# A change to a kernel

A Trainium2 kernel in Tile for eight cores. Each change is traced through the code before it is run; then its result is given, and at the end why.

## The inputs

From the reference program:

~~~python
D_MODEL = 2048
BATCH = 1
SEQ = 1024
DEPTH = 2
GRID_W = 64
CTX_LEN = 256
HEAD_DIM = 128
HALF_DIM = HEAD_DIM // 2
AXIS_FREQS = HEAD_DIM // 4
ROPE_THETA = 10000.0
N_HEADS_A = 8
N_KV_A = 2
N_HEADS_B = 8
N_KV_B = 2
G_A = N_HEADS_A // N_KV_A
G_B = N_HEADS_B // N_KV_B
Q_BLOCK = 128
WINDOW = 128
BAND = Q_BLOCK + 2 * WINDOW
ATTN_SCALE = HEAD_DIM ** -0.5
NEG_INF = -1e30
Q_W = (N_HEADS_A + N_HEADS_B) * HEAD_DIM
KV_A_W = N_KV_A * HEAD_DIM
KV_B_W = N_KV_B * HEAD_DIM
KV_W = 2 * KV_A_W + 2 * KV_B_W
ATTN_WIDTH = Q_W
EVEN_IN = Q_W + KV_W + ATTN_WIDTH
POOL_WIDTH = D_MODEL
POOL_SIZES = (2, 4, 8, 16)
N_POOL_GROUPS = len(POOL_SIZES)
POOL_GROUP = POOL_WIDTH // N_POOL_GROUPS
ODD_IN = 2 * POOL_WIDTH
EPS = 1e-6
N_EVEN = (DEPTH + 1) // 2
N_ODD = DEPTH // 2
kernel_name = 'hybrid_dit_gqa_window_pool_prefix'
_drawn_inputs = setup_float32
def setup_float32(seed: int = 0) -> dict:
    key = jax.random.key(0)
    ks = jax.random.split(key, 24)
    f32 = jnp.float32
    def nrm(k, shape, s):
        return jax.random.normal(k, shape, f32) * s
    return {
        'x': nrm(ks[0], (BATCH, SEQ, D_MODEL), 1.0),
        'c': nrm(ks[1], (BATCH, D_MODEL), 1.0),
        'ctx': nrm(ks[2], (BATCH, CTX_LEN, D_MODEL), 1.0),
        'c_ctx': nrm(ks[3], (D_MODEL,), 1.0),
        'ev_mod_w': nrm(ks[4], (N_EVEN, D_MODEL, 3 * D_MODEL), 0.5 * D_MODEL ** -0.5),
        'ev_mod_b': nrm(ks[5], (N_EVEN, 3 * D_MODEL), 0.02),
        'ev_pre_g': 1.0 + nrm(ks[6], (N_EVEN, D_MODEL), 0.05),
        'ev_post_g': 1.0 + nrm(ks[7], (N_EVEN, D_MODEL), 0.05),
        'ev_w_in': nrm(ks[8], (N_EVEN, D_MODEL, EVEN_IN), D_MODEL ** -0.5),
        'ev_q_norm': 1.0 + nrm(ks[9], (N_EVEN, HEAD_DIM), 0.05),
        'ev_k_norm': 1.0 + nrm(ks[10], (N_EVEN, HEAD_DIM), 0.05),
        'ev_sink': nrm(ks[11], (N_EVEN, N_HEADS_B), 0.5),
        'ev_w_out': nrm(ks[12], (N_EVEN, ATTN_WIDTH, D_MODEL), ATTN_WIDTH ** -0.5),
        'od_mod_w': nrm(ks[13], (N_ODD, D_MODEL, 3 * D_MODEL), 0.5 * D_MODEL ** -0.5),
        'od_mod_b': nrm(ks[14], (N_ODD, 3 * D_MODEL), 0.02),
        'od_pre_g': 1.0 + nrm(ks[15], (N_ODD, D_MODEL), 0.05),
        'od_post_g': 1.0 + nrm(ks[16], (N_ODD, D_MODEL), 0.05),
        'od_w_in': nrm(ks[17], (N_ODD, D_MODEL, ODD_IN), D_MODEL ** -0.5),
        'od_pool_w': nrm(ks[18], (N_ODD, N_POOL_GROUPS, POOL_GROUP, POOL_GROUP), POOL_GROUP ** -0.5),
        'od_pool_scale': 1.0 + nrm(ks[19], (N_ODD, POOL_WIDTH), 0.1),
        'od_w_out': nrm(ks[20], (N_ODD, POOL_WIDTH, D_MODEL), POOL_WIDTH ** -0.5),
    }
def setup_float32(seed=0):
    import zlib
    import numpy as np
    out = dict(_drawn_inputs(seed))
    spreads = {}
    factors = {'ev_pre_g': 3.188,
     'ev_post_g': 3.586,
     'ev_q_norm': 8.0,
     'ev_k_norm': 8.0,
     'ev_sink': 64.0,
     'od_mod_b': 2.739,
     'od_pre_g': 2.758,
     'od_post_g': 3.972}
    for name, (base, spread) in spreads.items():
        noise = np.random.default_rng([zlib.crc32(name.encode()), seed]).standard_normal(out[name].shape)
        drawn = base * np.exp(spread * noise) if base else spread * noise
        out[name] = __import__('jax').numpy.asarray(drawn.astype(out[name].dtype))
    for name, factor in factors.items():
        out[name] = (out[name] * factor).astype(out[name].dtype)
    return out
def setup_inputs():
    return {k: jnp.asarray(v).astype(jnp.bfloat16) for k, v in setup_float32(0).items()}
~~~

## The kernel

This version passes the check below. Parts that the changes do not touch are left out, as marked.

~~~python
from contextlib import ExitStack
import numpy as np
import ml_dtypes
from concourse import bass, mybir
from concourse.libnrt import (
    PhysicalAddress,
    get_dma_mask_from_physical,
    logical_to_physical_core_id,
)
F32 = mybir.dt.float32
F16 = mybir.dt.float16
BF = mybir.dt.bfloat16
ACTF = mybir.ActivationFunctionType
# ... lines 14 to 17 left out
EPS = 1e-6
SCALE = 128.0 ** -0.5
D = 2048
KT = 16
# ... lines 22 to 24 left out
def input_shard_spec():
    rows = ("core_a", "core_b")
# ... lines 27 to 60 left out
def _pool_consts():
    main = np.zeros((8, 128, 2, 2, 256), np.float32)
    halo = np.zeros((8, 16, 2, 256), np.float32)
# ... lines 64 to 78 left out
def _peer(arm, r):
    src = int(arm) % 128
    dst = logical_to_physical_core_id(arm.logical - arm.logical % 8 + r, arm.node_id_4)
# ... lines 82 to 87 left out
def kernel(tc, ins, outs):
    nc = tc.nc
    pe, act, dve, pool, sp = nc.tensor, nc.scalar, nc.vector, nc.gpsimd, nc.sync
# ... lines 91 to 93 left out
    c_rope = nc.inline_tensor(_rope_consts(), name="c_rope")
# ... lines 95 to 102 left out
    with es:
# ... lines 104 to 108 left out
        cst = es.enter_context(tc.sbuf_pool(name="cst", bufs=1))
        wp = es.enter_context(tc.sbuf_pool(name="wp", bufs=6))
        sb = es.enter_context(tc.sbuf_pool(name="sb", bufs=1))
        wk = es.enter_context(tc.sbuf_pool(name="wk", bufs=2))
# ... lines 113 to 119 left out
        ro = [sb.tile([128, D], F16, name=f"ro{r}") for r in range(2)]
        halo = sb.tile([16, 1024], F16, name="halo")
        cc = es.enter_context(tc.collective(
            replica_groups=groups,
            shared_outs=[m1g[:], m2g[:], kvx[:], ro[0][:], ro[1][:], halo[:], fin[:, :]],
# ... lines 125 to 127 left out
        s_o, s_f = cc.sems[4:11], cc.sems[11:15]
        x1 = [sb.tile([128, D], F16, name=f"x1_{r}") for r in range(2)]
        hh = sb.tile([128, 2, KT * 128], F16, name="hh")
        po = sb.tile([128, D], F16, name="po")
        gpg = sb.tile([128, D], F16, name="gpg")
        def send(dst, src, sem, rid, pnc, mask_):
            cc.remote_dma(dst, src, remote_sem=sem, pid=pnc, routing_id=rid, dma_engine_mask=mask_)
# ... lines 135 to 140 stand in the diff
            return wp.tile(list(shape), BF, name="w", tag="w")
        def const(name, src, shape, dt, eng=pool):
            t = cst.tile(shape, dt, name=name)
# ... lines 144 to 155 stand in the diff
        pool.dma_start(out=pg[0:16, :], in_=ins["ev_pre_g"][0, :].rearrange("(k p) -> k p", p=128))
# ... lines 157 to 164 stand in the diff
        cc_ = pid % 2
        ppid = pool.partition_id()
        mb = cst.tile([1, 2, 3, 256], BF, name="mb")
        wm1 = wtile()
        m1v = wm1[:].rearrange("p k (g n) -> p k g n", g=2)
        for i, nm in enumerate(("ev_mod_b", "od_mod_b")):
            sp.dma_start(
                out=mb[0:1, i, :, :],
# ... lines 173 to 186 stand in the diff
        dve.memset(nhalf[:], -0.5)
        dve.memset(postb[:], 1.0)
        ones = cst.tile([1, 128], BF, name="ones")
        dve.memset(ones[:], 1.0)
        def rstd_of(ssq, n, width):
            ms = sm.tile([128, 8], F32, name="ms", tag="ms")
            dve.tensor_scalar(ms[:, :width], ssq, 1.0 / n, EPS, ALU.mult, ALU.add)
            rs = sm.tile([128, 8], F32, name="rs", tag="rs")
            pool.tensor_tensor(rs[:, :width], ms[:, :width], nhalf[:, :width], ALU.pow)
            return rs
        e3 = ExitStack()
        mmp = e3.enter_context(tc.psum_pool(name="mm1", bufs=5))
        tpp = e3.enter_context(tc.psum_pool(name="tp1", bufs=3))
        def mm():
            return mmp.tile([128, 512], F32, name="mm", tag="mm")
        def tp(dt=F16):
            return tpp.tile([128, 2048 // mybir.dt.size(dt)], dt, name="tp", tag="mm")
# ... lines 204 to 207 left out
        xT = e0p.tile([128, KT, 320], F16, name="xT")
        ssx = cst.tile([128, 4], F32, name="ssx")
        dve.memset(ssx[:], 1.0)
        gm = mm()
        warm = mm()
        def heat(n):
            for _ in range(n):
                pe.matmul(warm[:], po[:, 0:128], hot, start=True, stop=True)
        def gemv(ks):
            for k in ks:
                for g in range(4):
# ... lines 219 to 235 stand in the diff
                act.activation(x1[0][:rows, cols], src[:rows, cols], ACTF.Square, accum_out=acc)
            else:
                dve.scalar_tensor_tensor(x1[1][:rows, cols], src[:rows, cols], 1.0, src[:rows, cols], ALU.mult, ALU.mult,
                                         accum_out=acc)
        heat(16)
        act.activation(th[:], cv[:], ACTF.Tanh, scale=0.5)
        dve.scalar_tensor_tensor(sl[:], th[:], 1.0, cv[:], ALU.add, ALU.mult)
# ... lines 243 to 278 stand in the diff
        holds = []
        def hold():
            n = len(holds)
            holds.append(n)
            pool.memset(mark[0:1, n:n + 1], 0.0)
            sp.dma_start(out=gate[0:1, n + 1:n + 2], in_=mark[0:1, n:n + 1])
        win = ins["ev_w_in"]
        paced = []
        def load(dst, src, pace=PACE):
            paced.append(sp.dma_start(out=dst, in_=src))
            if len(paced) > pace:
                tc.add_manual_dep(paced[-1].ins, paced[-1 - pace].ins.name, DEP, reason="pace")
        def load_part(t, w, base, stride, hs=range(4)):
            for h in hs:
                load(t[:, h * 4:(h + 1) * 4, :],
                     w[0, :, bass.ds(cc_ * stride + base, 512)].rearrange(
                         "(k p) n -> p k n", p=128)[:, h * 4:(h + 1) * 4, :])
            return t
        def load_cols(w, base, stride):
            return load_part(wtile(), w, base, stride)
        wqa = wtile()
# ... lines 300 to 306 stand in the diff
                load(wkv[:, h * 4:(h + 1) * 4, u * 128:(u + 1) * 128],
                     win[0, :, bass.ds(cc_ * 128 + (2048 + u * 256), 128)].rearrange(
                         "(k p) n -> p k n", p=128)[:, h * 4:(h + 1) * 4, :], 5)
        wqb = load_cols(win, 1024, 512)
        mask = cst.tile([128, 2, 256], BF, name="mask")
        sp.dma_start(out=mask[:], in_=c_mask[bass.ds(pid, 1), :, :, :].rearrange("o p r n -> p (o r) n"))
        wza = wtile()
        load_part(wza, win, 3072, 512, range(0, 2))
        def load_rows(src):
            t = wtile((128, 4, D))
            for k in range(4):
                load(t[:, k, :], src.rearrange("(k p) n -> p k n", p=128)[:, k, :])
# ... lines 319 to 323 left out
        shT = cst.tile([128, 2, 16], F32, name="shT")
        scT = cst.tile([128, 2, 16], F32, name="scT")
        for b in range(2):
            dve.scalar_tensor_tensor(
                scT[:].rearrange("p v (r b) -> p v r b", b=2)[:, :, :, b], mtv[:, b, :, :, 1], 1.0,
# ... lines 329 to 349 stand in the diff
                dve.scalar_tensor_tensor(s_t[:, r, 0, 0:64], rope[:, r, 1, 0:64], scale, g[:, 64:128], ALU.mult, ALU.mult)
# ... lines 351 to 356 stand in the diff
            kv = kvp[r]
            rk = sm.tile([128, 2], F32, name="rk", tag="rk")
            dve.memset(rk[:], 1.0)
            jk = wk.tile([128, D], BF, name="jk", tag="jk", bufs=1)
            ssq = sm.tile([128, 1], F32, name="ssq", tag="ssq")
            act.activation(jk[:, 0:128], kv[:, 0:128], ACTF.Square, accum_out=ssq[:])
            ms = sm.tile([128, 8], F32, name="ms", tag="ms")
            dve.tensor_scalar(ms[:, 0:1], ssq[:], 1.0 / 128, EPS, ALU.mult, ALU.add)
            pool.tensor_tensor(rk[:, 0:1], ms[:, 0:1], nhalf[:, 0:1], ALU.pow)
            kview = kv[:].rearrange("p (a b n) -> p a b n", a=2, b=2)[:, :, 0, :]
            t1 = kw.tile([128, 4, 128], F16, name="t1", tag="t1")
            t2 = kw.tile([128, 4, 128], F16, name="t2", tag="t2")
            dve.tensor_tensor(t1[:, 0:2, :], kview, tkc[:, r, :, :], ALU.mult)
            dve.tensor_tensor(t2[:, 0:2, 0:64], kview[:, :, 64:128], tks[:, r, :, 0:64], ALU.mult)
            dve.tensor_tensor(t2[:, 0:2, 64:128], kview[:, :, 0:64], tks[:, r, :, 64:128], ALU.mult)
            act.copy(ra[:, 0, r * 256 + 128:r * 256 + 256], kv[:, 128:256])
            act.copy(sb2[r][:, 128:256], kv[:, 384:512])
            dve.tensor_tensor(t1[:, 0:2, :], t1[:, 0:2, :], t2[:, 0:2, :], ALU.add)
            rot = kw.tile([128, 4, 128], F16, name="rot", tag="rot")
            dve.tensor_tensor(rot[:, 0:2, :], t1[:, 0:2, :], rk[:].unsqueeze(2).to_broadcast([128, 2, 128]), ALU.mult)
            return rot
        def k_ctx():
            kv = kvp[2]
            act.copy(ra[:, 0, 640:768], kv[:, 128:256])
            jk = wk.tile([128, D], BF, name="jk", tag="jk", bufs=1)
            ssq = sm.tile([128, 1], F32, name="ssq", tag="ssq")
            act.activation(jk[0:64, 0:128], kv[0:64, 0:128], ACTF.Square, accum_out=ssq[0:64, :])
            ms = sm.tile([128, 8], F32, name="ms", tag="ms")
            rs = sm.tile([128, 8], F32, name="rs", tag="rs")
            dve.tensor_scalar(ms[0:64, 0:1], ssq[0:64, :], 1.0 / 128, EPS, ALU.mult, ALU.add)
            pool.tensor_tensor(rs[0:64, 0:1], ms[0:64, 0:1], nhalf[0:64, 0:1], ALU.pow)
            rot = wk.tile([128, 128], F16, name="dg", tag="dg")
# ... lines 389 to 400 stand in the diff
                jk = wk.tile([128, D], BF, name="jk", tag="jk", bufs=1)
                ssq4 = sm.tile([128, 4], F32, name="ssq4", tag="ssq4")
                for h in range(4):
                    act.activation(jk[:, h * 128:(h + 1) * 128], qv[:, h, :], ACTF.Square, accum_out=ssq4[:, h:h + 1])
                ms = sm.tile([128, 8], F32, name="ms", tag="ms")
                dve.tensor_scalar(ms[:, 0:4], ssq4[:], 1.0 / 128, EPS, ALU.mult, ALU.add)
                pool.tensor_tensor(rsq[:, r, :], ms[:, 0:4], nhalf[:, 0:4], ALU.pow)
            t1 = kw.tile([128, 4, 128], F16, name="t1", tag="t1")
            t2 = kw.tile([128, 4, 128], F16, name="t2", tag="t2")
            tC, tS = tqc[:, r, br:br + 1, :], tqs[:, r, br:br + 1, :]
            dve.tensor_tensor(t1[:], qv, tC.to_broadcast([128, 4, 128]), ALU.mult)
# ... lines 412 to 416 left out
        def q_flip(rot, br, r):
# ... lines 418 to 420 left out
            act.copy(qT[:, br, r, :, :], t[:, 0:512].rearrange("p (h n) -> p h n", h=4))
        zs = sb.tile([128, 8, 256], F16, name="zs")
        def z_mm(z, blocks, x):
            for col, w, h in blocks:
                for k in range(KT):
                    pe.matmul(z[:, col * 128:(col + 1) * 128], w[:, k, h * 128:(h + 1) * 128], x(k),
                              start=(k == 0), stop=(k == KT - 1))
        def z_act(z, n):
            t = wk.tile([128, 512], F16, name="tz", tag="tz")
            act.activation(t[:, 0:n], z[:, 0:n], ACTF.Tanh, scale=0.5)
            return t
# ... lines 432 to 451 stand in the diff
        for r in range(2):
            for a in range(2):
                pe.transpose(ktp[:, (r * 2 + a) * 128:(r * 2 + a + 1) * 128], k_rots[r][:, a, :], i16[:])
        pe.transpose(ktp[:, 512:640], k_rots[2][:], i16[:])
        ktv = ktp[:, 0:512].rearrange("p (r a n) -> p r a n", r=2, a=2)
        dve.tensor_copy(ra[:, 0, 0:512].rearrange("p (r b n) -> p r b n", r=2, b=2)[:, :, 0, :], ktv[:, :, 0, :])
        act.copy(sb2[0][:, 0:128], ktv[:, 0, 1, :])
        act.copy(sb2[1][:, 0:128], ktv[:, 1, 1, :])
# ... lines 460 to 476 left out
        for pair in ((("ev_mod_w", 2), ("od_mod_w", 0)), (("od_mod_w", 1), ("od_mod_w", 2))):
            t = wtile()
            tv = t[:].rearrange("p k (g n) -> p k g n", g=2)
            for g, (nm, third) in enumerate(pair):
                for h in range(2):
                    load(tv[:, h * 8:(h + 1) * 8, g, :],
                         ins[nm][0, :, bass.ds(pid * 256 + third * 2048, 256)].rearrange(
                             "(p k) n -> p k n", p=128)[:, h * 8:(h + 1) * 8, :])
            wm2.append(tv)
        sp.dma_start(out=postb[0::4, :], in_=ins["ev_post_g"][0, :].rearrange("(r n) -> r n", r=8))
        sp.dma_start(out=postb[3::4, :], in_=ins["od_post_g"][0, :].rearrange("(r n) -> r n", r=8))
        wi = ins["od_w_in"]
        wu = [load_cols(wi, g * 512, 1024) for g in range(2)]
        wz1 = [load_cols(wi, 2048 + g * 512, 1024) for g in range(2)]
        q_flip(rots[0], 0, 0)
        q_flip(rots[1], 0, 1)
        rot = q_rope(qb[0], 1, 0)
# ... lines 494 to 500 stand in the diff
        z_out(z_act(z, 512), z, 512, zs[:, 0:4, 0:128])
        rvc = sb.tile([128, 2, 256], F16, name="rvc")
        rav = kvx[:].rearrange("p (b q) n -> p b q n", q=2)
        for br in range(2):
            for q in range(2):
                pool.tensor_copy(rvc[64 * q:64 * q + 64, :, br * 128:(br + 1) * 128], rav[64 * br:64 * br + 64, :, q, 896:1024])
# ... lines 507 to 515 stand in the diff
            q = qT[:, 0, r, h, :]
            for jj in range(2):
                pe.matmul(S[:, jj * 512:(jj + 1) * 512], q,
                          ra[:, 2 * jj:2 * jj + 2, 0:512].rearrange("p j (b n) -> p j b n", b=2)[:, :, :, 0:128],
# ... lines 520 to 523 left out
            S = sbp.tile([128, 1024], F32, name="SB", tag="SB")
# ... lines 525 to 532 left out
        def neg_max(S, scale=None):
# ... lines 534 to 538 left out
        def exp(S, nm, n, tag, scale=1.0):
# ... lines 540 to 543 left out
        def normalise(P, sm_, n):
            ri = sm.tile([128, 1], F32, name="ri", tag="ri")
            dve.reciprocal(ri[:], sm_[:])
            dve.tensor_scalar(P[:, 0:n], P[:, 0:n], ri[:, 0:1], None, ALU.mult)
        def pv(r, PT):
            vA = [ra[:, b // 2, (b % 2) * 256 + 128:(b % 2) * 256 + 256] for b in range(8)] + [rvc[:, b, 0:128] for b in range(2)]
            vB = [rb_[r][:, 128:256], sb2[1 - r][:, 128:256], rvc[:, 0, 128:256], rvc[:, 1, 128:256], sb2[r][:, 128:256]]
            o = mm()
            for base, vs in ((0, vA), (10, vB)):
                col = slice(0, 128) if base == 0 else slice(128, 256)
# ... lines 554 to 563 stand in the diff
            for arm in tc.SwitchCoreId([POOL], n=128):
                rid, pnc, m = _peer(arm, (arm.logical % 8) ^ 1)
                send(ro[r][:, cols], src[:, cols], sem, rid, pnc, m)
            cc.wait_inc(sem, 16, acquire=[ro[r][:, cols]], expected_ns=3000)
        def gemv2():
            gm = mm()
            for k in range(KT):
                for g in range(4):
                    pe.matmul(gm[32 * g:32 * g + 32, 0:256], cs[:, k, 0:32], wm2[g // 2][:, k, g % 2, :],
                              start=(k == 0), stop=False, tile_position=(0, 32 * g))
# ... lines 574 to 591 left out
        def modulation2():
# ... lines 593 to 597 left out
            dve.scalar_tensor_tensor(
                sc1[:].rearrange("p (r b) -> p b r", b=2), mtv[:, :, :, 2], 1.0,
                pgT[:, 16:32].rearrange("p (r b) -> p b r", b=2), ALU.add, ALU.mult)
            dve.tensor_tensor(gp[:], m2g[:], postb[:], ALU.mult)
        def sum_squares(x, n, acc, eng):
            if eng is act:
                jk = wk.tile([128, D], BF, name="jk", tag="jk", bufs=1)
                act.activation(jk[:, 0:n], x, ACTF.Square, accum_out=acc)
# ... lines 606 to 618 stand in the diff
            x, w = x1[r], D // n
            ssq = sm.tile([128, 4], F32, name="ssqo", tag="ssqo")
            for i in range(n):
                c = slice(i * w, (i + 1) * w)
                dve.tensor_tensor(x[:, c], x[:, c], gpg[:, c], ALU.mult)
                dve.tensor_scalar(x[:, c], x[:, c], rs[:, 0:1], None, ALU.mult)
                dve.tensor_tensor(x[:, c], x[:, c], xb[r][:, c], ALU.add)
                jk = wk.tile([128, D], BF, name="jk", tag="jk", bufs=1)
                act.activation(jk[:, 0:w], x[:, c], ACTF.Square, accum_out=ssq[:, i:i + 1])
            dve.reduce_sum(ssq[:, 0:1], ssq[:, 0:n], AX.X)
# ... lines 629 to 633 left out
        def flip2(r, dg):
            for k0 in range(0, KT, 4):
# ... lines 636 to 638 left out
                for k in range(4):
                    kk = k0 + k
                    if k0 % 8:
                        act.activation(hv[:, r, kk, :], t[:, k * 128:(k + 1) * 128], ACTF.Identity,
                                       scale=sc1[:, kk:kk + 1], bias=sh1[:, kk:kk + 1])
# ... lines 644 to 657 left out
        for i in range(-1, 8):
# ... lines 659 to 699 left out
            if more:
                normalise(PA, sA, 1280)
                PB, sB = exp(SB[:, 0:641], nB, 641, "PB")
                if zjob is not None:
                    z_mm(z, [(1, wz, h0 + 1)], hx)
                    zt = z_act(z, 256)
                normalise(PB, sB, 640)
                if zjob is not None:
                    z0 = h0 + 4 * zbr
# ... lines 709 to 714 stand in the diff
            if i == 4:
                po_n(0)
                po_n(1)
            if i == 5:
# ... lines 719 to 725 stand in the diff
        lp = es.enter_context(tc.sbuf_pool(name="lp", bufs=1, reuse_waits="tile"))
        mmp = es.enter_context(tc.psum_pool(name="mm2", bufs=8, reuse_waits="tile"))
        u = lp.tile([128, 2, 1024], F16, name="u", tag="u")
        zs1 = lp.tile([128, 8, 256], F16, name="zs1")
        def u_block(r, g):
            p = mm()
            for k in range(KT):
                pe.matmul(p[:], hv[:, r, k, :], wu[g][:, k, :], start=(k == 0), stop=(k == KT - 1))
            (act.copy if g else dve.tensor_copy)(u[:, r, g * 512:(g + 1) * 512], p[:])
# ... lines 735 to 741 stand in the diff
        dve.tensor_copy(po[:, 512:1024], p3[1][:])
        act.copy(po[:, 1024:1536], p3[2][:])
        flip2(0, dg_e)
        po_3 = out_mm(zs, wo, 1, 3)
        act.copy(po[:, 1536:2048], po_3[:])
        swap(1, 1, po)
        sp.dma_start(out=gate16[0:1, 0:1], in_=ro[1][0:1, 0:1])
        bt = lp.tile([128, 2, 2, 256], F16, name="bt")
        sp.dma_start(out=bt[:], in_=c_bt[bass.ds(pid, 1), :, :, :, :].rearrange("o p g r n -> p (o g) r n"))
        bth = lp.tile([16, 2, 256], F16, name="bth")
        sp.dma_start(out=bth[:], in_=c_bth[bass.ds(pid, 1), :, :, :].rearrange("o p g n -> p (o g) n"))
        plw = lp.tile([128, 2, 4, 512], BF, name="plw")
        for g in range(2):
# ... lines 755 to 761 stand in the diff
        z = mm()
        z_blocks(0, 1, z, range(0, 2))
        flip2(1, dg_o)
        z_blocks(0, 1, z, range(2, 4))
        u_block(1, 0)
        u_block(1, 1)
        for arm in tc.SwitchCoreId([POOL], n=128):
            me = arm.logical % 8
            j, c = me // 2, me % 2
            rid, pnc, m = _peer(arm, 2 * ((j + 1) % 4) + c)
            send(halo[0:8, :], u[120:128, 1, :], s_u, rid, pnc, _take(m, 8))
# ... lines 773 to 804 stand in the diff
            g, w = po1[r], D // 4
            for i in (2 * half, 2 * half + 1):
                c = slice(i * w, (i + 1) * w)
                dve.tensor_tensor(g[:, c], g[:, c], ro[r][:, c], ALU.add)
                sum_squares(g[:, c], w, ssq[:, i:i + 1], engines[i % 2])
        def half_gate(r, half):
            c = slice(half * 1024, (half + 1) * 1024)
            dve.tensor_tensor(po1[r][:, c], po1[r][:, c], gpg[:, c], ALU.mult)
        def rms(ssq):
            dve.reduce_sum(ssq[:, 0:1], ssq[:, 0:4], AX.X)
            return rstd_of(ssq[:, 0:1], D, 1)
# ... lines 816 to 826 left out
        def store(r, lo, n, sem):
            for arm in tc.SwitchCoreId([POOL, SP], n=128):
                if arm.logical % 8 == 0:
                    f = fin[r * 512:(r + 1) * 512, :].rearrange("(j p) (c n) -> j p c n", p=128, c=2)
                    o = out[0, :, :].rearrange("(j r p) (c n) -> r j p c n", r=2, p=128, c=2)[r]
                    sp.dma_start(out=o[0, :, 0, lo:lo + n], in_=x2[r][:, lo:lo + n])
                    cc.wait_inc(sem, 56, acquire=[f[:, :, :, lo:lo + n]])
                    sp.dma_start(out=o[:, :, 1, lo:lo + n], in_=f[:, :, 1, lo:lo + n])
                    sp.dma_start(out=o[1:4, :, 0, lo:lo + n], in_=f[1:4, :, 0, lo:lo + n])
        x2 = [lp.tile([128, D // 2], BF, name=f"x2_{r}", tag=("u", "x2")[r]) for r in range(2)]
        ssf = [sm.tile([128, 4], F32, name="ssf", tag="ssf") for _ in range(2)]
# ... lines 838 to 849 stand in the diff
        out_n(0, 2, dve.tensor_copy)
        out_n(0, 3, act.copy)
        swap(3, 0, po1[0], halves[1])
        half_sum(0, 0, ssf[0])
# ... lines 854 to 866 stand in the diff
        out_n(1, 2, act.copy)
        half_sum(1, 0, ssf[1])
        half_gate(1, 0)
# ... lines 870 to 881 stand in the diff
        for q in range(2):
            x2_piece(1, q * 512, 512, rs)
            give(1, q * 512, 512, s_f[1 + q])
            store(1, q * 512, 512, s_f[1 + q])
        order.close()
~~~

## The check

Each version is built for the chip and then run in the instruction-level simulator with its race detector on. The run must end, and the outputs must be finite and agree with the reference within bounds. A version can fail by a data race, a semaphore race, a deadlock, NaN or inf, wrong values, a read of memory that it has not written, or a refusal by the build. The simulator fills memory that was never written with NaN and refuses most reads of bytes that still belong to an earlier tile. Tile gives a tile its slot at its first write; tiles of one tag take their slots in the order in which the code first writes them, while other ready work may be reordered; a deadlock over slots is found when the kernel is built. The race detector takes semaphore waits and drains, with what follows from them, as order. Queue order serves between TensorE's matmuls and transposes, except in the row-tile case below; on another engine it does not order a compute instruction's write after an earlier compute instruction's read, whatever the distance. It also counts as data races, when nothing orders them, two engines on one PSUM bank and 32-partition quadrant, reads included; two matmuls from different row tiles of one tiling mode into one bank and quadrant; and two Pool instructions in which different Q7 cores both read or both write the same 16 partitions, the cores being counted from each operand's start partition. A wait on an engine's compute instruction covers its earlier compute instructions. Most reads of SBUF or PSUM bytes last written under another tensor's name are refused, padding included.

## Change 1, to the kernel above

~~~diff
--- before.py
+++ after.py
@@ -135,6 +135,9 @@
         e1 = ExitStack()
         ep = e1.enter_context(tc.sbuf_pool(name="ep", bufs=1))
         hT = ep.tile([128, KT, 320], F16, name="hT")
+        e2 = ExitStack()
+        kp = e2.enter_context(tc.sbuf_pool(name="kp", bufs=1, reuse_waits="tile"))
+        tkc, tks, tqc, tqs = (kp.tile([128, 2, 2, 128], F32, name=n) for n in ("tkc", "tks", "tqc", "tqs"))
         e0 = ExitStack()
         e0p = e0.enter_context(tc.sbuf_pool(name="e0p", bufs=1))
         def wtile(shape=(128, KT, 512)):
@@ -144,12 +147,10 @@
             eng.dma_start(out=t[:], in_=src)
             return t
         xb = [sb.tile([128, D], BF, name=f"xb{r}") for r in range(2)]
-        cx = e0p.tile([64, D], BF, name="cx")
         cv = cst.tile([128, 2, KT], BF, name="cv")
         sp.dma_start(out=cv[:, 0, :], in_=ins["c"][0, :].rearrange("(p k) -> p k", p=128))
         sp.dma_start(out=cv[:, 1, :], in_=ins["c_ctx"][:].rearrange("(p k) -> p k", p=128))
         sp.dma_start(out=xb[0][:], in_=ins["x"][0, 0:128, :])
-        sp.dma_start(out=cx[:], in_=ins["ctx"][0, :, :])
         i16 = const("i16", c_i16[:, :], [128, 128], F16)
         i32 = const("i32", c_i32[:, :], [32, 32], F32)
         pg = cst.tile([40, 128], BF, name="pg")
@@ -157,8 +158,6 @@
         pool.dma_start(out=pg[16:32, :], in_=ins["od_pre_g"][0, :].rearrange("(k p) -> k p", p=128))
         pool.dma_start(out=pg[32:40, :], in_=ins["od_pool_scale"][0, :].rearrange("(k p) -> k p", p=128))
         ibf = const("ibf", c_ibf[:, :], [128, 128], BF)
-        gq = const("gq", ins["ev_q_norm"][0:1, :].to_broadcast([128, 128]), [128, 128], BF)
-        gk = const("gk", ins["ev_k_norm"][0:1, :].to_broadcast([128, 128]), [128, 128], BF)
         snk = cst.tile([1, 4], BF, name="snk")
         postb = cst.tile([32, 256], BF, name="postb")
         pid = sp.partition_id()
@@ -173,14 +172,13 @@
                 in_=ins[nm][0:1, :].rearrange("o (g n) -> o g n", g=3)[:, :, bass.ds(pid * 256, 256)],
             )
         for h in range(4):
-            if h == 3:
-                sp.dma_start(out=xb[1][:], in_=ins["x"][0, 128:256, :])
             for g in range(2):
                 sp.dma_start(
                     out=m1v[:, h * 4:(h + 1) * 4, g, :],
                     in_=ins["ev_mod_w"][0, :, bass.ds(pid * 256 + g * 2048, 256)].rearrange(
                         "(p k) n -> p k n", p=128)[:, h * 4:(h + 1) * 4, :],
                 )
+        sp.dma_start(out=xb[1][:], in_=ins["x"][0, 128:256, :])
         nhalf = cst.tile([128, 8], F32, name="nhalf")
         hot = po[:, 0:512]
         dve.memset(hot, 0.0)
@@ -219,17 +217,13 @@
                     v, third = g // 2, g % 2
                     pe.matmul(gm[32 * g:32 * g + 32, 0:256], cs[:, k, 32 * v:32 * v + 32], wm1[:, k, third * 256:(third + 1) * 256],
                               start=False, stop=(k == KT - 1), tile_position=(0, 32 * g))
-        def xhat(src, rows, r, rs, cols=slice(0, D)):
-            xh = hh[:, r % 2, :]
-            dve.tensor_scalar(xh[:rows, cols], src[:rows, cols], rs[:rows, 0:1], None, ALU.mult)
-            return xh
         def flip(xh, rows, r):
             for k0 in range(0, KT, 8):
                 t = tp()
                 tv = t[:].rearrange("p (k r) -> p k r", k=8)
                 for k in range(8):
                     pe.transpose(tv[:, k, :rows], xh[:rows, (k0 + k) * 128:(k0 + k + 1) * 128], i16[:rows, :rows])
-                e = act.copy if (k0 == 0) else dve.tensor_copy
+                e = act.copy if (k0 == 0 or r == 1) else dve.tensor_copy
                 e(xT[:, k0:k0 + 8, r * 128:r * 128 + rows], tv[:, :, :rows])
         def square(src, rows, cols, acc, eng):
             if eng is act:
@@ -243,36 +237,34 @@
         dve.tensor_scalar(cs[:, :, 0::32].rearrange("p k v -> p v k"), sl[:], 0.5, None, ALU.mult)
         for g in range(4):
             pe.matmul(gm[32 * g:32 * g + 32, 0:256], ones[0:1, 0:32], mb[0:1, 0, g % 2, :], start=True, stop=False, tile_position=(0, 32 * g))
-        square(xb[0], 128, slice(0, D), ssx[:, 0:1], act)
-        square(cx, 64, slice(0, D), ssx[:64, 2:3], dve)
+        square(xb[0], 128, slice(0, 1024), ssx[:, 0:1], act)
+        square(xb[0], 128, slice(1024, D), ssx[:, 1:2], dve)
+        dve.tensor_tensor(ssx[:, 0:1], ssx[:, 0:1], ssx[:, 1:2], ALU.add)
         rs_o = rstd_of(ssx[:, 0:1], D, 1)
-        xh_o = xhat(xb[0], 128, 0, rs_o)
-        rs_c = rstd_of(ssx[:, 2:3], D, 1)
-        xh_c = xhat(cx, 64, 1, rs_c)
+        dve.tensor_scalar(hh[:, 0, :], xb[0][:], rs_o[:, 0:1], None, ALU.mult)
         gemv(range(0, 4))
-        flip(xh_o, 128, 0)
+        flip(hh[:, 0, :], 128, 0)
         gemv(range(4, 8))
-        flip(xh_c, 64, 2)
         pgt = tp(BF)
         pe.transpose(pgt[:, 0:40], pg[:], ibf[0:40, 0:40])
         pgT = cst.tile([128, 40], F32, name="pgT")
         dve.tensor_copy(pgT[:], pgt[:, 0:40])
         psh = cst.tile([128, 8], F32, name="psh")
         dve.tensor_scalar(psh[:], pgT[:, 32:40], 0.5, None, ALU.mult)
-        square(xb[1], 128, slice(0, 1024), ssx[:, 1:2], act)
-        square(xb[1], 128, slice(1024, D), ssx[:, 3:4], dve)
-        dve.tensor_tensor(ssx[:, 1:2], ssx[:, 1:2], ssx[:, 3:4], ALU.add)
-        rs_p = rstd_of(ssx[:, 1:2], D, 1)
-        xh_p = xhat(xb[1], 128, 1, rs_p)
+        heat(2)
         gemv(range(8, 12))
-        heat(4)
+        heat(3)
         gemv(range(12, 16))
-        m1 = e0p.tile([128, 256], F32, name="m1")
+        m1 = wk.tile([128, 256], F32, name="m1", tag="jd", bufs=1)
         act.copy(m1[:], gm[:, 0:256])
         i1 = cc.remote_dma_broadcast_einops(m1g[:], m1[0::32, :], remote_sem=s_m1, repeat="R p c -> S (R p) c")
         cc.wait_inc(s_m1, i1, acquire=[m1g[:]], expected_ns=2500)
-        flip(xh_p, 128, 1)
-        heat(3)
+        heat(8)
+        square(xb[1], 128, slice(0, 1024), ssx[:, 2:3], act)
+        square(xb[1], 128, slice(1024, D), ssx[:, 3:4], dve)
+        dve.tensor_tensor(ssx[:, 2:3], ssx[:, 2:3], ssx[:, 3:4], ALU.add)
+        rs_p = rstd_of(ssx[:, 2:3], D, 1)
+        act.activation(hh[:, 1, :], xb[1][:], ACTF.Identity, scale=rs_p[:, 0:1])
         gate = cst.tile([1, 8], F32, name="gate")
         gate16 = cst.tile([1, 8], F16, name="gate16")
         mark = cst.tile([1, 8], F32, name="mark")
@@ -300,7 +292,13 @@
         load_part(wqa, win, 0, 512, range(0, 1))
         sp.dma_start(out=gate[0:1, 0:1], in_=m1g[0:1, 0:1])
         sp.dma_start(out=snk[:], in_=ins["ev_sink"][0:1, :])
+        gq = const("gq", ins["ev_q_norm"][0:1, :].to_broadcast([128, 128]), [128, 128], BF)
+        gk = const("gk", ins["ev_k_norm"][0:1, :].to_broadcast([128, 128]), [128, 128], BF)
+        rope = wk.tile([128, 2, 2, 128], F32, name="rope", tag="jd", bufs=1)
+        pool.dma_start(out=rope[:], in_=c_rope[bass.ds(ppid, 1), :, :, :, :].rearrange("o p r s n -> p (o r) s n"))
         load_part(wqa, win, 0, 512, range(1, 4))
+        cx = wk.tile([128, D], BF, name="cx", tag="jk", bufs=1)
+        sp.dma_start(out=cx[0:64, :], in_=ins["ctx"][0, :, :])
         wkv = wtile()
         for h in range(4):
             for u in range(4):
@@ -329,21 +327,30 @@
                 pgT[:, 0:16].rearrange("p (o r b) -> p o r b", o=1, b=2)[:, :, :, b].to_broadcast([128, 2, 8]),
                 ALU.add, ALU.mult)
             dve.tensor_copy(shT[:].rearrange("p v (r b) -> p v r b", b=2)[:, :, :, b], mtv[:, b, :, :, 0])
+        def q_mm(br, r, q=None, ks=range(KT)):
+            w = (wqa, wqb)[br]
+            q = mm() if q is None else q
+            for k in ks:
+                pe.matmul(q[:], hT[:, k, r * 128:(r + 1) * 128], w[:, k, :], start=(k == 0), stop=(k == KT - 1))
+            return q
+        def h_row(k, r, eng):
+            rows = slice(r * 128, (r + 1) * 128)
+            if eng is act:
+                act.activation(hT[:, k, rows], xT[:, k, rows], ACTF.Identity, scale=scT[:, 0, k:k + 1], bias=shT[:, 0, k:k + 1])
+            else:
+                dve.tensor_scalar(hT[:, k, rows], xT[:, k, rows], scT[:, 0, k:k + 1], shT[:, 0, k:k + 1], ALU.mult, ALU.add)
         for k in range(KT):
-            dve.tensor_scalar(hT[:, k, 0:128], xT[:, k, 0:128], scT[:, 0, k:k + 1], shT[:, 0, k:k + 1], ALU.mult, ALU.add)
-            act.activation(hT[:, k, 128:256], xT[:, k, 128:256], ACTF.Identity, scale=scT[:, 0, k:k + 1], bias=shT[:, 0, k:k + 1])
+            h_row(k, 0, dve)
+        qa = [mm() for _ in range(2)]
+        q_mm(0, 0, qa[0], range(0, 8))
+        flip(hh[:, 1, :], 128, 1)
+        q_mm(0, 0, qa[0], range(8, KT))
         for k in range(KT):
-            dve.tensor_scalar(hT[:, k, 256:320], xT[:, k, 256:320], scT[:, 1, k:k + 1], shT[:, 1, k:k + 1], ALU.mult, ALU.add)
-        e0.close()
-        e2 = ExitStack()
-        kp = e2.enter_context(tc.sbuf_pool(name="kp", bufs=1, reuse_waits="tile"))
-        kw = e2.enter_context(tc.sbuf_pool(name="kw", bufs=2, reuse_waits="tile"))
-        rope = kp.tile([128, 2, 2, 128], F32, name="rope")
-        pool.dma_start(out=rope[:], in_=c_rope[bass.ds(ppid, 1), :, :, :, :].rearrange("o p r s n -> p (o r) s n"))
-        tkc = kp.tile([128, 2, 2, 128], F32, name="tkc")
-        tks = kp.tile([128, 2, 2, 128], F32, name="tks")
-        tqc = kp.tile([128, 2, 2, 128], F32, name="tqc")
-        tqs = kp.tile([128, 2, 2, 128], F32, name="tqs")
+            h_row(k, 1, act if k < 8 else dve)
+        q_mm(0, 1, qa[1])
+        ssc = cst.tile([64, 1], F32, name="ssc")
+        square(cx, 64, slice(0, D), ssc[:], act)
+        msc = cst.tile([64, 2], F32, name="msc")
         for r in range(2):
             for c_t, s_t, g, scale in ((tkc, tks, gk, 1.0), (tqc, tqs, gq, SCALE)):
                 dve.scalar_tensor_tensor(c_t[:, r, 0, :], rope[:, r, 0, :], scale, g[:], ALU.mult, ALU.mult)
@@ -351,6 +358,30 @@
                 dve.scalar_tensor_tensor(s_t[:, r, 0, 64:128], rope[:, r, 1, 64:128], scale, g[:, 0:64], ALU.mult, ALU.mult)
                 dve.tensor_scalar(c_t[:, r, 1, :], rope[:, r, 0, :], scale, None, ALU.mult)
                 dve.tensor_scalar(s_t[:, r, 1, :], rope[:, r, 1, :], scale, None, ALU.mult)
+        dve.tensor_scalar(msc[:, 0:1], ssc[:], 1.0 / D, EPS, ALU.mult, ALU.add)
+        pool.tensor_tensor(msc[:, 1:2], msc[:, 0:1], nhalf[0:64, 0:1], ALU.pow)
+        dve.tensor_scalar(hh[0:64, 0, :], cx[0:64, :], msc[:, 1:2], None, ALU.mult)
+        kvp = [mm() for _ in range(3)]
+        def kv_mm(r, ks):
+            for k in ks:
+                if r < 2:
+                    pe.matmul(kvp[r][:], hT[:, k, r * 128:(r + 1) * 128], wkv[:, k, :], start=(k == 0), stop=(k == KT - 1))
+                    continue
+                for br in range(2):
+                    pe.matmul(kvp[2][64 * br:64 * br + 64, 0:256], hT[:, k, 256:320], wkv[:, k, br * 256:(br + 1) * 256],
+                              start=(k == 0), stop=(k == KT - 1), tile_position=(0, 64 * br))
+        for k in range(12):
+            kv_mm(0, (k,))
+            kv_mm(1, (k,))
+            if k == 3:
+                flip(hh[:, 0, :], 64, 2)
+                for kk in range(KT):
+                    dve.tensor_scalar(hT[:, kk, 256:320], xT[:, kk, 256:320], scT[:, 1, kk:kk + 1], shT[:, 1, kk:kk + 1], ALU.mult, ALU.add)
+        e0.close()
+        kw = e2.enter_context(tc.sbuf_pool(name="kw", bufs=2, reuse_waits="tile"))
+        kv_mm(0, range(12, KT))
+        kv_mm(1, range(12, KT))
+        kv_mm(2, range(KT))
         qT = sb.tile([128, 2, 2, 4, 128], F16, name="qT")
         rsq = sb.tile([128, 2, 4], F32, name="rsq")
         def k_rope(r):
@@ -389,12 +420,6 @@
             dve.tensor_copy(rot[64:128, :], kv[64:128, 0:128])
             dve.scalar_tensor_tensor(rot[0:64, :], kv[0:64, 0:128], rs[0:64, 0:1], gk[0:64, :], ALU.mult, ALU.mult)
             return rot
-        def q_mm(br, r, q=None, ks=range(KT)):
-            w = (wqa, wqb)[br]
-            q = mm() if q is None else q
-            for k in ks:
-                pe.matmul(q[:], hT[:, k, r * 128:(r + 1) * 128], w[:, k, :], start=(k == 0), stop=(k == KT - 1))
-            return q
         def q_rope(q, br, r):
             qv = q[:].rearrange("p (h n) -> p h n", h=4)
             if br == 0:
@@ -432,20 +457,9 @@
         def z_out(t, z, n, dst):
             dve.scalar_tensor_tensor(dst, t[:, 0:n].rearrange("p (b q) -> p b q", q=128), 1.0,
                                      z[:, 0:n].rearrange("p (b q) -> p b q", q=128), ALU.add, ALU.mult)
-        qa = [q_mm(0, r) for r in range(2)]
-        kvp = [mm() for _ in range(3)]
-        for ks in (range(0, 12), range(12, KT)):
-            for k, r in ([(k, r) for k in ks for r in (2, 0, 1)] if ks[0] == 0 else [(k, r) for r in (2, 0, 1) for k in ks]):
-                if r < 2:
-                    pe.matmul(kvp[r][:], hT[:, k, r * 128:(r + 1) * 128], wkv[:, k, :], start=(k == 0), stop=(k == KT - 1))
-                    continue
-                for br in range(2):
-                    pe.matmul(kvp[2][64 * br:64 * br + 64, 0:256], hT[:, k, 256:320], wkv[:, k, br * 256:(br + 1) * 256],
-                              start=(k == 0), stop=(k == KT - 1), tile_position=(0, 64 * br))
         rots = [q_rope(qa[r], 0, r) for r in range(2)]
-        k_rots = [k_rope(0)]
-        kc = k_ctx()
-        k_rots += [k_rope(1), kc]
+        k_rots = [k_rope(0), k_rope(1)]
+        k_rots.append(k_ctx())
         qb = [mm()]
         q_mm(1, 0, qb[0])
         ktp = tp()
@@ -494,7 +508,7 @@
         q = q_mm(1, 1)
         q_flip(rot, 1, 0)
         rot = q_rope(q, 1, 1)
-        z = mm()
+        z = tpp.tile([128, 512], F32, name="z0", tag="mm")
         z_mm(z, [(h, wza, h) for h in range(3)], lambda k: hT[:, k, 0:128])
         q_flip(rot, 1, 1)
         z_mm(z, [(3, wza, 3)], lambda k: hT[:, k, 0:128])
@@ -507,9 +521,9 @@
         e3.close()
         e2.close()
         e4 = ExitStack()
-        mmp = tpp = e4.enter_context(tc.psum_pool(name="mma", bufs=3, reuse_waits="tile"))
         sap = e4.enter_context(tc.psum_pool(name="sa_", bufs=1, reuse_waits="tile"))
         sbp = e4.enter_context(tc.psum_pool(name="sb_", bufs=1, reuse_waits="tile"))
+        mmp = tpp = e4.enter_context(tc.psum_pool(name="mma", bufs=3, reuse_waits="tile"))
         ap_ = e4.enter_context(tc.sbuf_pool(name="att", bufs=2, reuse_waits="tile"))
         def scores_a(r, h):
             S = sap.tile([128, 1536], F32, name="SA", tag="SA")
@@ -554,10 +568,10 @@
                 for b, v in enumerate(vs):
                     pe.matmul(o[:, col], v, PT[:, base + b, :], start=(b == 0), stop=(b == len(vs) - 1))
             return o
-        def out_mm(src, w, r, n):
+        def out_mm(src, w, r, n, ks=(0, 4, 1, 5, 2, 6, 3, 7)):
             p = mm()
-            for k in (0, 4, 1, 5, 2, 6, 3, 7):
-                pe.matmul(p[:], src[:, k, r * 128:(r + 1) * 128], w[k // 4][:, k % 4, n * 512:(n + 1) * 512], start=(k == 0), stop=(k == 7))
+            for k in ks:
+                pe.matmul(p[:], src[:, k, r * 128:(r + 1) * 128], w[k // 4][:, k % 4, n * 512:(n + 1) * 512], start=(k == ks[0]), stop=(k == ks[-1]))
             return p
         def swap(i, r, src, cols=slice(0, D)):
             sem = s_o[i]
@@ -606,13 +620,14 @@
             else:
                 jd = wk.tile([128, 1024], BF, name="jd", tag="jd", bufs=1)
                 dve.scalar_tensor_tensor(jd[:, 0:n], x, 1.0, x, ALU.mult, ALU.mult, accum_out=acc)
-        def chain_sum(r, src, n=2):
-            x, w = x1[r], D // n
+        def chain_add(r, src, n=2):
+            for i in range(n):
+                c = slice(i * D // n, (i + 1) * D // n)
+                dve.tensor_tensor(x1[r][:, c], src[:, c], ro[r][:, c], ALU.add)
+        def chain_squares(r, n=2):
             ssq = sm.tile([128, 4], F32, name="ssqo", tag="ssqo")
             for i in range(n):
-                c = slice(i * w, (i + 1) * w)
-                dve.tensor_tensor(x[:, c], src[:, c], ro[r][:, c], ALU.add)
-                sum_squares(x[:, c], w, ssq[:, i:i + 1], (act, dve)[i % 2])
+                sum_squares(x1[r][:, i * D // n:(i + 1) * D // n], D // n, ssq[:, i:i + 1], (act, dve)[i % 2])
             dve.reduce_sum(ssq[:, 0:1], ssq[:, 0:n], AX.X)
             return rstd_of(ssq[:, 0:1], D, 1)
         def chain_gate(r, rs, n=2):
@@ -709,6 +724,7 @@
                     z_out(zt, z, 256, zs[:, z0:z0 + 2, zr * 128:(zr + 1) * 128])
             if i == 7:
                 gate_rows(0)
+                rs_e = chain_squares(0)
             if cur is not None:
                 last = (pv(heads[i][0], PT), *heads[i])
             cur = (PA, PB) if more else None
@@ -719,7 +735,7 @@
                 po_n(3)
                 swap(0, 0, po)
             if i == 6:
-                rs_e = chain_sum(0, po)
+                chain_add(0, po)
         finish(last)()
         e4.close()
         e1.close()
@@ -735,7 +751,11 @@
         def z_blocks(r, g, z, hs):
             z_mm(z, [(h, wz1[g], h) for h in hs], lambda k: hv[:, r, k, :])
             if hs[-1] == 3:
-                z_out(z_act(z, 512), z, 512, zs1[:, g * 4:g * 4 + 4, r * 128:(r + 1) * 128])
+                t = z_act(z, 512)
+                zp = wk.tile([128, 512], F16, name="zp", tag="jd", bufs=1)
+                for d in range(4):
+                    act.activation(zp[:, d * 128:(d + 1) * 128], z[:, d * 128:(d + 1) * 128], ACTF.Identity, scale=psh[:, g * 4 + d:g * 4 + d + 1])
+                z_out(t, zp, 512, zs1[:, g * 4:g * 4 + 4, r * 128:(r + 1) * 128])
         p3 = [out_mm(zs, wo, 1, n) for n in range(3)]
         dg_e = chain_gate(0, rs_e)
         act.copy(po[:, 0:512], p3[0][:])
@@ -755,7 +775,8 @@
             load(plw[:, g, :, :], ins["od_pool_w"][0, g, :, :].rearrange("(k p) n -> p k n", p=128))
         wo1 = [load_rows(ins["od_w_out"][0, br * 512:(br + 1) * 512, :]) for br in range(2)]
         u_block(0, 0)
-        rs_o = chain_sum(1, po)
+        chain_add(1, po)
+        rs_o = chain_squares(1)
         u_block(0, 1)
         dg_o = chain_gate(1, rs_o)
         z_blocks(0, 0, mm(), range(4))
@@ -773,32 +794,35 @@
             rid, pnc, m = _peer(arm, 2 * ((j - 1) % 4) + c)
             send(halo[8:16, :], u[0:8, 0, :], s_u, rid, pnc, _take(m, 8))
         cc.wait_inc(s_u, 16, acquire=[halo[:]], expected_ns=3000)
-        z_blocks(1, 0, mm(), range(4))
         gate_rows(1)
         plT = qT[:].rearrange("p a r h n -> p (a r h n)").rearrange("p (k n) -> p k n", k=8)
+        pools = []
         for cb in range(0, 8, 2):
             g = cb // 4
             p = mm()
             for q in range(2):
                 cols = slice((cb + q) * 128, (cb + q + 1) * 128)
-                dst = p[:, q * 256:(q + 1) * 256]
-                pe.matmul(dst, u[:, 0, cols], bt[:, g, 0, :], start=True, stop=False)
-                pe.matmul(dst, u[:, 1, cols], bt[:, g, 1, :], start=False, stop=False)
-                pe.matmul(dst, halo[:, cols], bth[:, g, :], start=False, stop=True)
+                for r in range(2):
+                    pe.matmul(p[:, q * 256:(q + 1) * 256], u[:, r, cols], bt[:, g, r, :], start=(r == 0 and q == 0), stop=False)
+            pools.append(p)
+        z10 = mm()
+        z_blocks(1, 0, z10, range(0, 2))
+        for cb in range(0, 8, 2):
+            g, p = cb // 4, pools[cb // 2]
+            for q in range(2):
+                cols = slice((cb + q) * 128, (cb + q + 1) * 128)
+                pe.matmul(p[:, q * 256:(q + 1) * 256], halo[:, cols], bth[:, g, :], start=False, stop=(q == 1))
             (act.copy if cb % 4 else dve.tensor_copy)(plT[:, cb:cb + 2, :], p[:].rearrange("p (q n) -> p q n", q=2))
         po1 = [lp.tile([128, D], F16, name=f"po1_{r}") for r in range(2)]
         y1 = zs
-        def mix(r):
+        def mix(r, g):
             rows = slice(r * 128, (r + 1) * 128)
-            for g in range(2):
-                p = mm()
-                for dd in range(4):
-                    for k in range(4):
-                        pe.matmul(p[:, dd * 128:(dd + 1) * 128], plw[:, g, k, dd * 128:(dd + 1) * 128], plT[:, g * 4 + k, rows],
-                                  start=(k == 0), stop=(k == 3))
-                for dd in range(4):
-                    db = g * 4 + dd
-                    dve.scalar_tensor_tensor(y1[:, db, rows], p[:, dd * 128:(dd + 1) * 128], psh[:, db:db + 1], zs1[:, db, rows], ALU.mult, ALU.mult)
+            p = mm()
+            for dd in range(4):
+                for k in range(4):
+                    pe.matmul(p[:, dd * 128:(dd + 1) * 128], plw[:, g, k, dd * 128:(dd + 1) * 128], plT[:, g * 4 + k, rows],
+                              start=(k == 0), stop=(k == 3))
+            dve.tensor_tensor(y1[:, g * 4:g * 4 + 4, rows], p[:].rearrange("p (d n) -> p d n", d=4), zs1[:, g * 4:g * 4 + 4, rows], ALU.mult)
         dpid = dve.partition_id()
         dc = (dpid % 2) * 1024
         def half_sum(r, half, ssq, engines=(act, act)):
@@ -838,12 +862,15 @@
         cols = [slice(n * 512, (n + 1) * 512) for n in range(4)]
         halves = [slice(0, 1024), slice(1024, D)]
         def out_n(r, n, evac):
-            p = out_mm(y1, wo1, r, n)
+            p = out_mm(y1, wo1, r, n, range(8))
             if evac is not None:
                 evac(po1[r][:, cols[n]], p[:])
             return p
         manual(PE, ACT, DVE, POOL)
-        mix(0)
+        z_blocks(1, 0, z10, range(2, 3))
+        mix(0, 0)
+        mix(0, 1)
+        z_blocks(1, 0, z10, range(3, 4))
         out_n(0, 0, dve.tensor_copy)
         out_n(0, 1, act.copy)
         swap(2, 0, po1[0], halves[0])
@@ -854,13 +881,15 @@
         half_gate(0, 0)
         z = mm()
         z_blocks(1, 1, z, range(0, 3))
-        half_sum(0, 1, ssf[0])
+        half_sum(0, 1, ssf[0], (act, dve))
+        rs = rms(ssf[0])
         half_gate(0, 1)
+        mix(1, 0)
         z_blocks(1, 1, z, range(3, 4))
-        rs = rms(ssf[0])
-        mix(1)
+        mix(1, 1)
         x2_piece(0, 0, 1024, rs)
         give(0, 0, 1024, s_f[0])
+        store(0, 0, 1024, s_f[0])
         out_n(1, 0, act.copy)
         out_n(1, 1, act.copy)
         swap(4, 1, po1[1], halves[0])
@@ -870,12 +899,10 @@
         for q in range(2):
             c = slice(1536 + q * 256, 1792 + q * 256)
             p = mm()
-            for k in (0, 4, 1, 5, 2, 6, 3, 7):
+            for k in range(8):
                 pe.matmul(p[:, 0:256], y1[:, k, 128:256], wo1[k // 4][:, k % 4, c], start=(k == 0), stop=(k == 7))
             act.copy(po1[1][:, c], p[:, 0:256])
         swap(5, 1, po1[1], halves[1])
-        hold()
-        store(0, 0, 1024, s_f[0])
         half_sum(1, 1, ssf[1], (act, dve))
         rs = rms(ssf[1])
         half_gate(1, 1)
~~~

### Trace

**Step 1. Inventory in diff order.**
- Hunk 1: `kp` opens before `e0`, holding four F32 tables of 2048 B each.
- Hunks 2-4: `cx` leaves `e0p`; `gq`/`gk` and the `xb[1]` load move later.
- Hunk 5: `xhat` goes; `flip` uses ACT for row 1.
- Hunk 6: row 0 squares split over `ssx[:, 0:2]`; `m1` moves to `wk` tag `jd`; `heat` counts change; `hh[:, 1, :]` is now made by ACT.
- Hunk 7: `gq`, `gk`, `rope` (tag `jd`) and `cx` (tag `jk`) are loaded after the m1g gate.
- Hunks 8-9: `h_row`, `q_mm`, flips and `kv_mm` are interleaved; `ssc`, `msc` are new; `e0` closes later; `kw` follows.
- Hunks 10-11: `q_mm` is moved; `k_ctx` comes after `k_rope(1)`.
- Hunk 12: the first `z` comes from `tpp`.
- Hunk 13: PSUM pool order `sa_`, `sb_`, `mma`.
- Hunks 14-17: `out_mm` gets `ks`; `chain_sum` splits into add and squares.
- Hunk 18: `z_blocks` folds `psh` in through `zp` (tag `jd`).
- Hunks 19-20: `chain_sum(1, po)` becomes add and squares; halo matmuls are split from four open banks; `mix(r, g)`.
- Hunks 21-23: last-phase order; a `hold()` is removed; `store(0)` moves ahead of `swap(4)`.

**Step 2. Pool nesting and space.** Opening order is e1, e2, e0. `e0.close()` comes first, then `kw` is added to e2, then e2 and e1 close, so nesting holds. Bytes: hT 16·320·2 = 10240, kp 4·2048 = 8192, xT 10240, giving 28672. Previously: 10240 + max(15360, 10240 + 8192) = 28672. Growth is 0. The later `lp` holds u 4096, zs1 4096, bt 2048, bth 1024, plw 8192, po1 8192, x2_1 2048 = 29696 in the place of `ep`, and that version built. The new peak is 1024 B below it over what is visible. Hidden `e0p` lines cannot be counted, but no printed line puts more there.

**Step 3. Tag `jd`, one slot.** Sizes: m1 1024, rope 2048, jd 2048, zp 1024; the slot stays 2048. Could rope's DMA overwrite m1 during the broadcast? m1's readers include the remote DMA, so its release waits for that access, and rope's first write waits for the release. rope's last readers are the DVE table ops, ahead of any `jd`. m1's release needs nothing from rope, so there is no cycle.

**Step 4. Tag `jk`.** cx is [128, D] BF = 4096 B, the size of jk. Only rows 0:64 are written; readers are `square(cx, 64, ...)` and `hh[0:64, 0, :]` from `cx[0:64, :]`. Rows 64:128 are never read. The next jk, in `k_rope(0)`, is written after both in code order.

**Step 5. hh and statistics.** `hh[:, 0, :]` is read by flip(.., 0), then `hh[0:64, 0, :]` is rewritten for the context and `flip(hh[:, 0, :], 64, 2)` reads `xh[:64]`. Tile tracks the overwrite against the transposes. flip writes `xT[..., 256:320]` before the DVE loop reads it, all after k == 3. ssx columns: 0+1 for row 0, 2+3 for row 1, and `ssc` for context. Each is written by `accum_out` first. The divisor D matches in `msc`, and its pow reads `nhalf[0:64]`, memset earlier. `gk` and `gq` are loaded before the tables.

**Step 6. PSUM, first phase.** mm1 has 5 slots. gm is last read by `act.copy(m1)`, warm is last written by `heat(8)`. Then qa0, qa1, kvp0, kvp1, kvp2 make five live tiles. qb follows q_rope, which frees a qa. Does anything needed by q_rope wait for a sixth tile? No: flips use `tpp`, with 3 slots, and evacuate at once. `kvp[r]` sees k 0..11, then 12..15, with start only at 0 and stop at 15. kvp[2] runs 0..15 in column tiles 0 and 64, disjoint quadrants. Interleaved transposes land in other banks, so bits are untouched. `qa[0]` runs 0..7 then 8..15 likewise.

**Step 7. k_rots order.** The list is r0, r1, ctx; `ktp` reads `k_rots[0]`, `[1]`, `[2]` as before. k_ctx's rot uses tag `dg`, not kw's `rot`.

**Step 8. z0 and the e4 order.** z0 is [128,512] F32, one bank. The e4 pools take 3+2+3 = 8 banks. Could SA meet a pending read of an mm bank? `reuse_waits="tile"` makes it wait for those tiles. No reader needs SA first.

**Step 9. Open pooling groups.** For cb=0: q0 r0 start=True clears the bank's bits on all four quadrants and writes columns 0:256. q0 r1 adds. q1 r0 start=False finds clear bits in 256:512 and overwrites; q1 r1 adds. Halo matmuls then add to both. Could q1 r0 run ahead of q0 r0? Both read `u[:, 0, :]` columns from the same evacuation and the same `bt`, so neither becomes ready earlier, and code order favours q0. The first q never gets stop=True, but the bank's last matmul, q=1's halo matmul, does; the Trainium skill's PSUM page says last_mm has no effect on hardware. A z10 matmul between touches its own bank. cb = 2, 4, 6 repeat this in their own banks. Open tiles: 4 + z10 = 5 of 8.

**Step 10. zp arithmetic.** z has channels on partitions, and block d is channel block g·4+d, matching the old `psh[:, db:db + 1]`. Old: p·psh·((t+1)·z). New: p·((t+1)·(z·psh)). Equal apart from an fp16 rounding. `mix` takes one PSUM input, p, and one SBUF input, which is legal. The reads of `zs1`: mix(0,0) and mix(0,1) follow z_blocks(0,0) and (0,1); mix(1,0) follows z10's block 3; mix(1,1) follows `z_blocks(1, 1, z, range(3, 4))`.

**Step 11. Chain split.** `chain_add(0, po)` at i=6 reads po after swap(0); `chain_squares(0)` at i=7 reads x1[0]. `chain_gate(0, rs_e)` is later and rs_o comes after it.

**Step 12. store(0) moved, hold removed.** On core 0, Pool now waits for s_f[0] = 56 before swap(4). Does any peer's give(0) need core 0's swap(4)? Peers give after x2_piece(0), which depends on swaps 2 and 3, both past on core 0. Those sends precede the peers' own swap(4) wait, so no cycle forms. The removed hold wrote `mark` and `gate` only; SP's read of f is still ordered by `cc.wait_inc(... acquire=...)`. The 56 is still met by s_f[0]'s increments alone.

**Step 13. Manual order.** rms(ssf[0]) comes after half_sum(0,1); its `rs` is read by x2_piece(0), ahead of rms(ssf[1]). jd use runs zp(1,0), half_sum(0,1), zp(1,1), in one order. `z_blocks(1, 0, z10, range(2, 3))` has hs[-1] = 2 and does not evacuate; range(3,4) does.

**Step 14. Weighing.** No fault was followed to an end. The riskiest new access is the q=1 accumulate without start in the pooling banks, closed by `start=(r == 0 and q == 0)` issued first in that bank. Next come the SBUF peak with unseen `e0p` tiles and the m1/rope slot. The forecast is that the version should pass.

Verdict before the run: it passes the check (chance of passing: 80 in 100).

### Result

The version passed the check.

## Why change 1 passed

A near version was refused by the build:

~~~text
ValueError: Not enough space for pool "lp" with 29 kb per partition, max_allocated=0 in MemoryType.SB. There was 28.125 kb per partition left
Pool allocated at kernel.py:852
~~~

From that version to this one:

~~~diff
--- before.py
+++ after.py
@@ -753,5 +753,5 @@
             if hs[-1] == 3:
                 t = z_act(z, 512)
-                zp = wk.tile([128, 512], F16, name="zp", tag="zp", bufs=1)
+                zp = wk.tile([128, 512], F16, name="zp", tag="jd", bufs=1)
                 for d in range(4):
                     act.activation(zp[:, d * 128:(d + 1) * 128], z[:, d * 128:(d + 1) * 128], ACTF.Identity, scale=psh[:, g * 4 + d:g * 4 + d + 1])
@@ -804,5 +804,5 @@
                 cols = slice((cb + q) * 128, (cb + q + 1) * 128)
                 for r in range(2):
-                    pe.matmul(p[:, q * 256:(q + 1) * 256], u[:, r, cols], bt[:, g, r, :], start=(r == 0), stop=False)
+                    pe.matmul(p[:, q * 256:(q + 1) * 256], u[:, r, cols], bt[:, g, r, :], start=(r == 0 and q == 0), stop=False)
             pools.append(p)
         z10 = mm()
@@ -812,5 +812,5 @@
             for q in range(2):
                 cols = slice((cb + q) * 128, (cb + q + 1) * 128)
-                pe.matmul(p[:, q * 256:(q + 1) * 256], halo[:, cols], bth[:, g, :], start=False, stop=True)
+                pe.matmul(p[:, q * 256:(q + 1) * 256], halo[:, cols], bth[:, g, :], start=False, stop=(q == 1))
             (act.copy if cb % 4 else dve.tensor_copy)(plT[:, cb:cb + 2, :], p[:].rearrange("p (q n) -> p q n", q=2))
         po1 = [lp.tile([128, D], F16, name=f"po1_{r}") for r in range(2)]
~~~

Space in SBUF and four open pooling banks are the two tight places. `lp` needs 29696 B: u 4096, zs1 4096, bt 2048, bth 1024, plw 8192, two po1 tiles 8192, x2_1 2048. That is the 29 kb in the message. With `tag="zp", bufs=1`, `zp` held a slot of its own of 512·2 = 1024 B, and 28.125 kb was left. With `tag="jd"` it shares the existing 2048 B slot, so 29.125 kb is left: 128 B spare, computed from the message.

The near version's other difference was masked by the refusal, so it was not run. All pooling banks now stay open until their halo matmuls. With `start=(r == 0)`, the q=1 start would clear the bank's written-bits, q=0's columns included. The later `start=False` halo matmul would then overwrite the local sums in columns 0:256. By the Trainium skill's PSUM page, a start clears the whole 2 KiB bank in the quadrants written. `start=(r == 0 and q == 0)` avoids this: q=1's first matmul finds clear bits and overwrites, then everything adds. Before the change, q=0's halo matmul came before q=1's start, so q=0's sums were complete when that start cleared the bits.

On a chip. No chip run of this version is shown, and a pass in the simulator leaves that open.

The trace in hindsight. The forecast was right. Step 9 decided the accumulation. Steps 2 and 3 bear on the space: step 2's 29696 B equals the message's 29 kb, and step 3 has `zp` share the `jd` slot. Step 2 took the fit of `lp` from the earlier version and did not count the new `cst` tiles `ssc` and `msc`.

Step 12 is false in "Pool now waits for s_f[0] = 56 before swap(4)": `cc.wait_inc` there executes nothing and holds no engine. Core 0's later reads and writes of the acquired `f` wait, here the SP stores from `fin`. No cycle follows either way.

Step 9's "code order favours q0" holds in this kernel: these matmuls stand in a region where `manual(PE, ACT, DVE)` keeps TensorE's written order. Step 2 left unseen `e0p` tiles open, and the build settles that they fit. Step 13's order of `jd` uses is right as far as it goes, but it leaves out the last one, in `half_sum(1, 1, ssf[1], (act, dve))`, which follows zp(1,1) in the code.

Step 4 is false in "The next jk, in `k_rope(0)`": `rots = [q_rope(qa[r], 0, r) for r in range(2)]` comes before `k_rots`, and `q_rope` with `br == 0` makes a `jk` tile. That tile is still written after both readers of `cx` in code order, so the step's conclusion stands.

To carry over. When accumulation groups sharing a PSUM bank and 32-partition quadrant are kept open for a later matmul, check that only the first matmul issued in that bank and quadrant starts. When a small tile is added to a long-lived pool, add up the later pool in bytes and see whether the tile needs a slot of its own.
